# A change to a kernel

A Trainium2 kernel in raw Bass. Each change is traced through the code before it is run; then its result is given, and at the end why.

## The inputs

From the reference program:

~~~python
D_MODEL = 1024
BATCH = 1
SEQ = 512
DEPTH = 1
CHUNK = 64
Q_BLOCK = 128
ROPE_THETA = 500000.0
NORM_EPS = 1e-6
A_HEADS = 8
A_HEAD_DIM = 64
IDX_HEADS = 8
IDX_DIM = 64
TOPK_KEYS = 256
B_HEADS = 4
B_QK_DIM = 64
B_V_DIM = 2 * B_QK_DIM
ROT_DIM = A_HEAD_DIM // 4
N_EXPERTS = 32
TOP_EXPERTS = 4
D_EXPERT = 1024
SWIGLU_LIMIT = 7.0
SWIGLU_ALPHA = 1.702
MOE_BLOCK = 128
SPLITS = (A_HEADS * A_HEAD_DIM,
          A_HEAD_DIM,
          A_HEAD_DIM,
          IDX_HEADS * IDX_DIM,
          IDX_DIM,
          IDX_HEADS,
          B_HEADS * 2 * B_QK_DIM,
          B_HEADS * 2 * B_QK_DIM,
          B_HEADS * B_V_DIM)
D_IN = sum(SPLITS)
SPLIT_OFFSETS = np.cumsum(SPLITS)[:-1].tolist()
D_MIX = A_HEADS * A_HEAD_DIM + B_HEADS * B_V_DIM
kernel_name = 'hybrid_dsa_diffattn_moe_block'
_drawn_inputs = setup_inputs
def setup_inputs(seed: int = 0) -> dict:
    key = jax.random.key(seed)
    ks = jax.random.split(key, 24)
    f32 = jnp.float32
    L = DEPTH
    nrm = lambda k, shape, scale: jax.random.normal(k, shape, f32) * scale
    gain = lambda k, shape: 1.0 + 0.02 * jax.random.normal(k, shape, f32)
    x = jax.random.normal(ks[0], (BATCH, SEQ, D_MODEL), f32)
    offsets = jax.random.randint(ks[1], (BATCH, 1), 0, 4096) * CHUNK
    positions = (offsets + jnp.arange(SEQ)[None, :]).astype(jnp.int32)
    return {
        'x': x,
        'positions': positions,
        'g_attn': gain(ks[2], (L, D_MODEL)),
        'w_in': nrm(ks[3], (L, D_MODEL, D_IN), D_MODEL ** -0.5),
        'g_qa': gain(ks[4], (L, A_HEAD_DIM)),
        'g_ka': gain(ks[5], (L, A_HEAD_DIM)),
        'g_idx_k': gain(ks[6], (L, IDX_DIM)),
        'lambda_q1': nrm(ks[7], (L, B_QK_DIM), 0.1),
        'lambda_k1': nrm(ks[8], (L, B_QK_DIM), 0.1),
        'lambda_q2': nrm(ks[9], (L, B_QK_DIM), 0.1),
        'lambda_k2': nrm(ks[10], (L, B_QK_DIM), 0.1),
        'g_qb': gain(ks[11], (L, B_QK_DIM)),
        'g_kb': gain(ks[12], (L, B_QK_DIM)),
        'g_subln': gain(ks[13], (L, B_V_DIM)),
        'w_o': nrm(ks[14], (L, D_MIX, D_MODEL), D_MIX ** -0.5),
        'g_ffn': gain(ks[15], (L, D_MODEL)),
        'w_router': nrm(ks[16], (L, D_MODEL, N_EXPERTS), D_MODEL ** -0.5),
        'b_router': nrm(ks[17], (L, N_EXPERTS), 0.01),
        'w_gu': nrm(ks[18], (L, N_EXPERTS, D_MODEL, 2 * D_EXPERT), D_MODEL ** -0.5),
        'b_gu': nrm(ks[19], (L, N_EXPERTS, 2 * D_EXPERT), 0.02),
        'w_down': nrm(ks[20], (L, N_EXPERTS, D_EXPERT, D_MODEL), D_EXPERT ** -0.5),
        'b_down': nrm(ks[21], (L, N_EXPERTS, D_MODEL), 0.02),
    }
def setup_inputs(seed=0):
    import zlib
    import numpy as np
    out = dict(_drawn_inputs(seed))
    spreads = {}
    factors = {'g_qa': 4.275,
     'g_ka': 6.712,
     'lambda_k2': 12.84,
     'b_gu': 5.723,
     'b_down': 6.583,
     'b_router': 3.193,
     'g_kb': 2.79}
    for name, (base, spread) in spreads.items():
        noise = np.random.default_rng([zlib.crc32(name.encode()), seed]).standard_normal(out[name].shape)
        drawn = base * np.exp(spread * noise) if base else spread * noise
        out[name] = __import__('jax').numpy.asarray(drawn.astype(out[name].dtype))
    for name, factor in factors.items():
        out[name] = (out[name] * factor).astype(out[name].dtype)
    return out
~~~

## The kernel

This version passes the check below. Parts that the changes do not touch are left out, as marked.

~~~python
import math
from contextlib import ExitStack
import numpy as np
import concourse.bass as bass
from concourse import mybir
ALU = mybir.AluOpType
ACT = mybir.ActivationFunctionType
AX = mybir.AxisListType
F32 = mybir.dt.float32
F32R = mybir.dt.float32r
BF16 = mybir.dt.bfloat16
I32 = mybir.dt.int32
U32 = mybir.dt.uint32
P = 128
SEQ, D = 512, 1024
T = SEQ // P
KD = D // P
CHUNK = 64
ROPE_THETA = 500000.0
EPS = 1e-6
HA, HI, HB, HD = 8, 8, 4, 64
ROT = HD // 4
HALF = ROT // 2
TOPK = min(256, SEQ // 4)
E, TOPE, DE = 32, 4, 1024
LIMIT, ALPHA = 7.0, 1.702
LAM_INIT = 0.8 - 0.6 * math.exp(0.0)
FAR = 2 ** 14
INV_FREQ = np.array([ROPE_THETA ** (-j / ROT) for j in range(0, ROT, 2)]).astype(np.float32)
ROUND_BY = 1.5 * 2.0 ** 23
TWO_PI = (201 / 32, 253 / 128 * 2.0 ** -10, 2 * math.pi - 201 / 32 - 253 / 128 * 2.0 ** -10)
PI_BELOW = 3.1415925
MASKED = -1e30
TAKEN = -3e38
O_AQ, O_AK, O_AV, O_IQ = 0, 512, 576, 640
O_IK, O_IW, O_BQ, O_BK, O_BV = 1152, 1216, 1224, 1736, 2248
CHUNKS = [("iq", [(O_IQ, 512)]), ("kvi", [(O_IK, 72), (O_AK, 128)]), ("aq", [(O_AQ, 512)]),
          ("bq", [(O_BQ, 512)]), ("bk", [(O_BK, 512)]), ("bv", [(O_BV, 512)])]
CH = {c[0]: i for i, c in enumerate(CHUNKS)}
C_IW, C_AV = 64, 136
WO = len(CHUNKS)
WIDTH = [sum(n for _, n in c[1]) for c in CHUNKS] + [512, 512]
ITEMS = [(c, t) for c in range(len(CHUNKS)) for t in range(T) if not (CHUNKS[c][0] == "iq" and t == 0)]
ITEM_NO = {it: u for u, it in enumerate(ITEMS)}
ROUNDS_TOPK = TOPK // 8
PARTS = 4
ATTEND_AT = {14: 4, 15: 4, 16: 3, 17: 3, 18: 2, 20: 2, 21: 3, 22: 3}
def has_heads(u):
    return CHUNKS[ITEMS[u][0]][0] != "bv"
def keys_of(t):
    return P * (t + 1)
def unit(n):
    if n < 16:
        return n // 8, 8 + n % 8
    if n < 32:
        return (n - 16) // 8, n % 8
    return n // 16, n % 16
UNITS = 16 * T
NO = {unit(n): n for n in range(UNITS)}
def product_of(n):
    if not 0 <= n < UNITS:
        return None
    t, j = unit(n)
    if j < 8:
        return ("B", t, j // 2) if j % 2 else None
    return ("A", t, j - 8)
LATE = {13: [("mix_a", 0)], 21: [("mix_a", 1)],
# ... lines 68 to 84 left out
    def next_search(n):
        for _ in range(n):
            if search and ("iscore", search[0][1], HI - 1) in plan:
                plan.append(search.pop(0))
    def lower():
        split = [st[1] for st in plan if st[0] == "w_lo"]
        ready = [st[1] for st in plan if st[0] == "w_hi" and st[1] not in split]
        if plan[-1][0] == "w_hi":
            ready = ready[:-1]
        plan.extend(("w_lo", m) for m in ready[:1])
# ... lines 95 to 121 left out
        def back(d, keep=lambda name: name != "bv"):
            u = s - d
            return [u] if 0 <= u < n_items and keep(CHUNKS[ITEMS[u][0]][0]) else []
        def all_of(kind, us):
            for u in us:
                plan.append((kind, u))
        def not_bk(name):
            return name not in ("bk", "bv")
        def only_bk(name):
            return name == "bk"
# ... lines 132 to 163 left out
PLAN = make_plan()
def number(kinds, count=lambda st: 1):
    at, out = 0, {}
    for st in PLAN:
        if st[0] in kinds:
            out[st] = at
            at += count(st)
    out["all"] = at
    return out
def turns_in(st):
    if st[0] == "turn_heads":
        name = CHUNKS[ITEMS[st[1]][0]][0]
        return {"iq": 2, "aq": 2, "bq": 2, "kvi": 1, "bk": 4}[name]
    return {"turn_h": 1, "turn_p": 1, "turn_y": 2, "turn_x1": 2, "route": 1}[st[0]]
TURN = number(("turn_h", "turn_heads", "turn_p", "turn_y", "turn_x1", "route"), turns_in)
SPLIT = number(("turn_h", "turn_y"), turns_in)
SCORE = number(("iscore", "score"))
PROD = number(("turn_p",))
COMBO = number(("combine",))
REL_PRODS = 2 * HA + HB
HEADED = [u for u in range(len(ITEMS)) if has_heads(u)]
NORMED = [u for u in HEADED if CHUNKS[ITEMS[u][0]][0] != "iq"]
N_TOPK_SCORES = HI * (T - 1)
NG, ND = KD, KD // 2
NCH = NG + ND
PER_ROUND = NCH * E
RAW, HL = 8, 4
LEAD = 2
SIG_TOP = 1.0 / (1.0 + math.exp(-ALPHA * LIMIT))
DENSE_AT = [(0, 3), (0, 5), (1, 1), (1, 3)]
ROUNDS = SEQ // P
def build(nc, x, positions, g_attn, w_in, g_qa, g_ka, g_idx_k, lambda_q1, lambda_k1,
          lambda_q2, lambda_k2, g_qb, g_kb, g_subln, w_o, g_ffn, w_router, b_router,
          w_gu, b_gu, w_down, b_down, out):
    with ExitStack() as ctx:
        at = {"free": 16512}
        def place(name, shape, dt, offset=None):
            size = int(np.prod(shape[1:])) * mybir.dt.size(dt)
            size = -(-size // 32) * 32
            if offset is None:
                offset = at["free"]
                at["free"] += size
            return nc.alloc_sbuf_tensor_at(name, shape, dt, offset=offset).ap()
        def sem(name):
            return ctx.enter_context(nc.semaphore(name))
        base = at["free"]
        W0 = place("W0", [P, 2, KD, 512], F32R)
        QA = place("QA", [P, HA, SEQ], F32R)
        W1 = place("W1", [P, 2, KD, 512], F32R)
        HT = place("HT", [P, 2, KD, SEQ], F32R)
        QB = place("QB", [P, 2 * HB, SEQ], F32R)
        KAI = place("KAI", [P, 2, 2, SEQ], F32R)
        stk = place("stk", [P, 2, 8, P], F32R)
        WR = place("WR", [P, 4, 1024], F32)
        VB = place("VB", [P, T, 512], F32)
        VA = place("VA", [P, T, HD], F32)
# ... lines 220 to 228 left out
        KB = W0
        IQ = QB
        Ew = raw
        PT = sq
        y = WR[:, 0, :]
        def yA_of(t):
            return yA[:, t, :] if t < 2 else y[:, 0:512]
        def yB_of(t):
            return y[:, 0:512] if t == 1 else y[:, 512:1024]
        def heads_yB(t):
            return yB_of(t).rearrange("p (h d) -> p h d", h=HB)
        def y_block(t, k):
            return yA_of(t)[:, k * P:(k + 1) * P] if k < 4 else yB_of(t)[:, (k - 4) * P:(k - 3) * P]
# ... lines 242 to 246 left out
        GF = rel.rearrange("p a b -> p (a b)")
# ... lines 248 to 271 left out
        identb = place("identb", [P, P], BF16)
# ... lines 273 to 312 left out
        ones = place("ones", [P, P], BF16)
# ... lines 314 to 324 left out
        ps = ctx.enter_context(nc.psum_tensor("ps", [P, 8, 512], F32))
        S_BANK, TP_BANK, ACC, OB, OA = 0, 2, 4, 6, 7
        GU, DN, TP = 0, 4, 6
        hd = nc.dram_tensor("h_rows", (SEQ, D), F32).ap()
# ... lines 329 to 399 left out
        gate_ps = sem("gate_ps")
        gslot_ok = sem("gslot_ok")
# ... lines 402 to 424 left out
        def rows_of(t):
            return slice(t * P, (t + 1) * P)
        def bc(row):
            return row[0].partition_broadcast(P)
# ... lines 429 to 437 left out
        SMALL = 16 * len(small)
        def name_of(u):
            return CHUNKS[ITEMS[u][0]][0]
        def wbuf(c):
            return {WO: HT, WO + 1: W1}.get(c, (W0, W1)[c % 2])
        def part_of(m):
            c, q = m // 4, m % 4
            return wbuf(c)[:, :, :, rows_of(q)] if c == WO else wbuf(c)[:, :, 2 * q:2 * q + 2, 0:WIDTH[c]]
        def split_w_lo(eng, m):
            b = part_of(m)
            eng.wait_ge(w_hi, m + 1)
            eng.tensor_tensor(b[:, 1], piece(m), b[:, 0].bitcast(F32), ALU.subtract).then_inc(w_lo, 1)
        def wait_wbuf(eng, m):
            c = m // 4
            if c == WO:
                eng.wait_ge(projected, ITEM_NO[(CH["bv"], m % 4)] + 1)
            elif c == WO + 1:
                eng.wait_ge(projected, len(ITEMS))
            elif c >= 2:
                eng.wait_ge(projected, ITEM_NO[(c - 2, T - 1)] + 1)
        def piece(m):
            if m // 4 == WO:
                return WR[:, m % 4, :].rearrange("p (k n) -> p k n", k=KD)
            n = WIDTH[m // 4]
            return WR[:, m % 4, 0:2 * n].rearrange("p (k n) -> p k n", k=2)
        def wait_piece(eng, m):
            eng.wait_ge(piece_in[m % 4], 16 * sum(len(CHUNKS[j // 4][1]) if j // 4 < WO else 1
                                                  for j in range(m % 4, m + 1, 4)))
        def heads_of(u):
            r = raw[:, u % 4, :]
            if name_of(u) == "kvi":
                return 2, r[:, 0:144].rearrange("p (h d) -> p h d", h=2)[:, :, 0:HD]
            return 8, r.rearrange("p (h d) -> p h d", h=8)
        def is_key(u):
            return name_of(u) in ("kvi", "bk")
        def gain_of(u):
            if name_of(u) == "kvi":
                return gh[:, 3:5, :]
            return gh[:, 2:3, :].to_broadcast([P, 8, HD])
        def rope_tables(u):
            t = ITEMS[u][1]
            if name_of(u) in ("aq", "bq"):
                n = ("aq", "bq").index(name_of(u))
                return gtab[:, n, 0, t, :], gtab[:, n, 1, t, :]
            return cosr[:, t, :], sinr[:, t, :]
        def wait_raw(eng, u):
            v = u - 4
            if v >= 0 and has_heads(v):
                eng.wait_ge(heads_lo, HEADED.index(v) + 1)
        def wait_stack(eng, u):
            k = HEADED.index(u)
            last = k - 1 if is_key(u) or (k and is_key(HEADED[k - 1])) else k - 2
            if last >= 0:
                st = ("turn_heads", HEADED[last])
                eng.wait_ge(turned, TURN[st] + turns_in(st))
        def turned_heads(u, j):
            t = ITEMS[u][1]
            cols = rows_of(t)
            slot = HEADED.index(u) % 2
            name = name_of(u)
            if name == "kvi":
                return ([stk[:, c, h, :] for h in range(2) for c in range(2)], KAI[:, :, :, cols])
            if name == "bk":
                return ([stk[:, j // 2, 4 * (j % 2) + h, :] for h in range(4)],
                        KB[:, j // 2, :, :][:, 4 * (j % 2):4 * (j % 2) + 4, cols])
            dst = {"iq": IQ, "aq": QA, "bq": QB}[name]
            return [stk[:, slot, 4 * j + h, :] for h in range(4)], dst[:, 4 * j:4 * j + 4, cols]
        def tbank(g):
            return ps[:, TP_BANK + g % 2, :]
        def wait_bank(eng, g):
            if g >= 2:
                eng.wait_ge(turn_read[g % 2], g // 2)
        def wait_turns(eng, g):
            eng.wait_ge(turn_read[0], (g + 1) // 2)
            eng.wait_ge(turn_read[1], g // 2)
        def through(st):
            return TURN[st] + turns_in(st)
        def last_unit(pr):
            kind, t, h = pr
            return NO[(t, 2 * h + 1 if kind == "B" else 8 + h)]
        def e_of(n):
            if n < 16:
                return rel[:, 0, 256 * (n % 2):256 * (n % 2) + 256]
            return rel[:, 0, rows_of(n % 4)] if n < 24 else Ew[:, n % 4, :]
        def pt_of(st):
            i = PROD[st]
            return rel[:, 1, 256 * (i % 2):256 * (i % 2) + 256] if i < REL_PRODS else PT[:, i % 2, :]
        def e_in(pr):
            n = last_unit(pr)
            return e_of(n - 1 if pr[0] == "B" else n)
        def exp_no(n):
            return SCORE[("score", n)] + 1
        def combo_no(pr):
            return COMBO[("combine", pr)] + 1
        def values_no(which, t, h):
            return PROD[("turn_p", (which, t, h))] + 1
        def pv_bank(which, t):
            return OA if (which, t) in (("A", 0), ("B", 0), ("B", 2), ("B", 3)) else OB
        def is0(r):
            return isinstance(r, int) and r == 0
        def after(eng, s, value):
            if not (isinstance(value, int) and value <= 0):
                eng.wait_ge(s, value)
        def chunk_no(e, c):
            if c < NG:
                return c if e == 0 else NCH * e - ND + c
            return NCH * e + c + (2 * ND if e < E - 1 else 0)
        def chunks():
            for i in range(E + 1):
                for c in range(NG if i < E else 0):
                    yield i, c
                for c in range(NG, NCH if i else NG):
                    yield i - 1, c
        def done(r, e, c):
            return PER_ROUND * r + chunk_no(e, c) + 1
        def chunk_src(e, c):
            if c < NG:
                return w_gu[0, e, c * P:(c + 1) * P, :]
            return w_down[0, e].rearrange("(q j p) n -> q p j n", q=ND, j=2)[c - NG]
        def slot_ps(j):
            return ps[:, DN + j if j < 2 else TP + 1, 0:1]
        def gates_ps(j):
            return ps[:, DN + j if j < 2 else TP, 0:3]
        def a_of(e):
            return xT if e == E - 1 else aT
        def dn_bank(e):
            return GU if e == E - 1 else DN
        found_ps = ps[:, TP, 0:5]
        def load_chunk(eng, r, e, c):
            n = chunk_no(e, c)
            w = wraw[n % RAW]
            after(eng, chunk_lo, PER_ROUND * r + n - RAW + 1)
            eng.dma_start(w if c < NG else w.rearrange("p (j n) -> p j n", j=2), chunk_src(e, c)) \
               .then_inc(landed[n % RAW], 16)
        def split_hi(act, r, e, c):
            n = chunk_no(e, c)
            act.wait_ge(landed[n % RAW], 16 * (PER_ROUND // RAW * r + n // RAW + 1))
            after(act, chunk_used, PER_ROUND * r + n - HL + 1)
            act.activation(whl[:, n % HL, 0, :], wraw[n % RAW], ACT.Copy).then_inc(chunk_hi, 1)
        def split_lo(eng, r, e, c):
            n = chunk_no(e, c)
            eng.wait_ge(chunk_hi, done(r, e, c))
            eng.tensor_tensor(whl[:, n % HL, 1, :], wraw[n % RAW], whl[:, n % HL, 0, :].bitcast(F32),
                              ALU.subtract).then_inc(chunk_lo, 1)
        def more_rounds(eng, one_round):
            eng.wait_ge(counted, 1)
            most = eng.value_load(cnt[0:1, 0:1], min_val=0, max_val=SEQ)
            with eng.Fori(1, ROUNDS) as r:
                with eng.If(most > r * P):
                    one_round(r)
                eng.nop()
        block = ctx.enter_context(nc.Block())
        @block.sync
        def _(sp):
            for t in range(T):
                sp.dma_start(xs[:, t, :], x[0, rows_of(t), :]).then_inc(x_in[t], 16)
            for m in range(4 * (WO + 2)):
# ... lines 595 to 608 left out
                if m == 3:
                    for dst, row in small:
                        sp.dma_start(dst, row, allow_slow_non_contiguous=True).then_inc(small_in, 16)
            sp.wait_ge(values_ok, values_no("B", 0, HB - 1))
            sp.dma_start(GF, bc(g_ffn)).then_inc(gf_in, 16)
# ... lines 614 to 632 left out
            def stream(r):
                for e, c in chunks():
                    if not is0(r) or chunk_no(e, c) >= RAW:
                        load_chunk(sp, r, e, c)
# ... lines 637 to 640 left out
        def _(pool):
            steps = [0]
            def link(ins):
                steps[0] += 1
                ins.then_inc(pool_step, 1)
                pool.wait_ge(pool_step, steps[0])
# ... lines 647 to 653 left out
            link(pool.iota(iota, pattern=[[1, P]], base=0, channel_multiplier=0,
                           allow_small_or_imprecise_dtypes=True))
            link(pool.memset(ones, 1.0))
            link(pool.affine_select(out=tri, in_=ones, compare_op=ALU.is_gt, fill=0.0, base=0,
                                    pattern=[[1, P]], channel_multiplier=-1))
            link(pool.iota(tokf, pattern=[[0, 1]], base=0, channel_multiplier=1,
                           allow_small_or_imprecise_dtypes=True))
            link(pool.memset(tokg, 0.0))
            link(pool.tensor_copy(tokg[:, :, :, 3], tokf.unsqueeze(2).to_broadcast([P, T, E + 1])))
            for t in range(T):
                link(pool.memset(tokg[:, t, :, 4], float(P * t - FAR)))
# ... lines 665 to 672 left out
            for st in PLAN:
# ... lines 674 to 684 left out
                elif st[0] == "mix_norm":
                    pool.wait_ge(yroot, st[1] + 1)
                    yB = heads_yB(st[1])
                    link(pool.tensor_tensor(yB, yB, rstd[:, 4, 0:HB].unsqueeze(2)
                                            .to_broadcast([P, HB, 2 * HD]), ALU.mult))
                    pool.tensor_tensor(yB, yB, gsub.unsqueeze(1).to_broadcast([P, HB, 2 * HD]), ALU.mult) \
                        .then_inc(yb_ok, 1)
                elif st[0] == "biases":
# ... lines 693 to 704 left out
            def gather(r, j):
                pool.wait_ge(idx_ok, E * r + j + 1)
                after(pool, xT_ps, 2 * E * r + 2 * max(j - 1, 0))
                if not is0(r):
                    pool.tensor_tensor(passed[:, j:j + 1], zero, zero, ALU.add).then_inc(passed_ok, 1)
                pool.indirect_dma_start(xg[j % 2], None, hd, bass.IndirectOffsetOnAxis(ap=idx[:, j:j + 1], axis=0),
                                        bounds_check=SEQ - 1, oob_is_err=False).then_inc(gathered[j % 2], 16)
            def scatter(r, e):
                pool.wait_ge(yrow_ok, T + E * r + e + 1)
                pool.wait_ge(scattered, 16 * (T + E * r + e))
                if not is0(r):
                    pool.tensor_tensor(passed[:, E + e:E + e + 1], zero, zero, ALU.add).then_inc(passed_ok, 1)
                pool.indirect_dma_start(out[0], bass.IndirectOffsetOnAxis(ap=idx[:, e:e + 1], axis=0),
                                        ysb, None, bounds_check=SEQ - 1, oob_is_err=False,
                                        compute_op=ALU.add).then_inc(scattered, 16)
            def add_dense(t):
                pool.wait_ge(yrow_ok, t + 1)
                after(pool, scattered, 16 * t)
                pool.dma_start(out[0, rows_of(t), :], ysb, accum_op=ALU.add).then_inc(scattered, 16)
            def pool_round(r):
                gather(r, 0)
                gather(r, 1)
                for i in range(E + 2):
                    if is0(r) and i == 0:
                        add_dense(0)
                    if is0(r) and i == 1:
                        for t in range(1, T):
                            add_dense(t)
                    if i >= 2:
                        scatter(r, i - 2)
                    if i + 2 < E:
                        gather(r, i + 2)
                if not is0(r):
                    pool.wait_ge(passed_ok, 2 * E * r)
                    pool.wait_ge(scattered, 16 * (T + E * r + E))
# ... lines 740 to 742 left out
        def _(act):
            act.dma_start(gcol, g_attn[0].rearrange("(k p) -> p k", p=P), allow_slow_non_contiguous=True) \
               .then_inc(gcol_in, 16)
            act.dma_start(gfcol, g_ffn[0].rearrange("(k p) -> p k", p=P), allow_slow_non_contiguous=True) \
               .then_inc(gfcol_in, 16)
            for t in range(T):
# ... lines 749 to 751 left out
            for st in PLAN:
# ... lines 753 to 783 left out
                elif kind == "heads_hi":
# ... lines 785 to 789 left out
                    if is_key(u):
                        act.activation(stk[:, 0, 0:n, :].rearrange("p h (c d) -> p h c d", c=2),
                                       view.unsqueeze(2).to_broadcast([P, n, 2, HD]), ACT.Copy) \
                           .then_inc(heads_hi, 1)
                    else:
# ... lines 795 to 809 left out
                elif kind == "iscore":
                    v, w = SCORE[st], keys_of(st[1])
                    act.wait_ge(score_ps, v + 1)
                    if v >= 2:
                        act.wait_ge(rel_used, v - 1)
                    act.activation(rel[:, v % 2, 0:w], ps[:, S_BANK + v % 2, 0:w], ACT.Relu) \
                       .then_inc(score_read, 1)
                elif kind == "score":
# ... lines 818 to 836 left out
                    if t >= 2 and j == 8:
                        act.wait_ge(y_ok, t - 1)
                    act.activation(e_of(n)[:, 0:w], ps[:, S_BANK + v % 2, 0:w], ACT.Exp,
                                   bias=nmax[:, t % 2, j:j + 1], accum_out=lsum[:, t % 2, j:j + 1]) \
                       .then_inc(score_read, 1)
# ... lines 842 to 850 left out
                elif kind == "mix_b":
# ... lines 852 to 858 left out
                    if t >= 2:
                        act.wait_ge(turned, through(("turn_y", 0 if t == 2 else t - 1)))
                    yB, bank = heads_yB(t), pv_bank("B", t)
                    for h in range(HB):
                        by = rl[:, t % 2, 2 * h:2 * h + 1]
                        act.activation(yB[:, h, :], ps[:, bank, rows_of(h)], ACT.Copy, scale=by)
                        ins = act.activation(ps[:, bank, rows_of(h)], ps[:, bank, rows_of(h)], ACT.Square,
                                             scale=by, accum_out=ss[:, 4, h:h + 1])
                    ins.then_inc(y_squared, 1)
# ... lines 868 to 906 left out
            def slots(r, j):
                after(act, gate_ps, E * r + j - 1)
                after(act, slots_ok, E * r + j)
                for t in range(T):
                    ins = act.activation(ohd[:, t, :], iota, ACT.Abs, bias=rank[:, t, j:j + 1], scale=-1.0)
                ins.then_inc(ohd_ok, 1)
                act.wait_ge(ohd_ok, (E - 2) * r + j - 1)
                act.activation(oh[:, j % 2], ohd, ACT.Relu, bias=1.0, scale=-1.0).then_inc(slots_ok, 1)
            def pick_gu(r, e):
                after(act, bias_mm, E * r + e)
                act.activation(sel_gu, pick[:, e:e + 1].to_broadcast([P, P]), ACT.Copy).then_inc(pick_ok, 1)
            def turn_g_hi():
                act.wait_ge(gT_ps, 1)
                act.activation(gT[:, 0, :], ps[0:2 * E, TP, :], ACT.Copy).then_inc(gT_hi, 1)
            def dense_rows(t):
                act.wait_ge(dense_ps, t + 1)
                after(act, scattered, 16 * t)
                act.activation(ysb.rearrange("p (a n) -> p a n", a=2), ps[:, DN:DN + 2, :], ACT.Copy) \
                   .then_inc(yrow_ok, 1)
            def turn_x_hi(r, j):
                after(act, chunk_used, PER_ROUND * r if j == 0 else done(r, j - 1, NG - 1))
                for b in range(2):
                    act.wait_ge(xT_ps, 2 * E * r + 2 * j + b + 1)
                    act.activation(xT[:, 0, 4 * b:4 * b + 4, :],
                                   ps[:, TP + b, :].rearrange("p (k n) -> p k n", k=4), ACT.Copy) \
                       .then_inc(xT_hi, 1)
            def turn_a_hi(r, e):
                if e == E - 1:
                    act.wait_ge(chunk_used, done(r, e, NG - 1))
                else:
                    after(act, chunk_used, PER_ROUND * r if e == 0 else done(r, e - 1, NCH - 1))
                for b in range(2):
                    act.wait_ge(aT_ps, 2 * E * r + 2 * e + b + 1)
                    act.activation(a_of(e)[:, 0, 4 * b:4 * b + 4, :],
                                   ps[:, TP + b, :].rearrange("p (k n) -> p k n", k=4), ACT.Copy) \
                       .then_inc(aT_hi, 1)
            def sigmoid(r, e):
                act.wait_ge(chunk_used, done(r, e, NG - 1))
                after(act, act_ok, E * r + e)
                act.activation(acts[:, 0, :].rearrange("p (a n) -> p a n", a=2), ps[:, GU:GU + 2, :], ACT.Sigmoid,
                               scale=ALPHA).then_inc(sig_ok, 1)
            def y_rows(r, e):
                act.wait_ge(chunk_used, done(r, e, NCH - 1))
                act.wait_ge(gslot_ok, E * r + e + 1)
                act.wait_ge(scattered, 16 * (T + E * r + e))
                act.activation(ysb.rearrange("p (a n) -> p a n", a=2), ps[:, dn_bank(e):dn_bank(e) + 2, :], ACT.Copy,
                               scale=gslot[:, e:e + 1]).then_inc(yrow_ok, 1)
            def act_round(r):
                pick_gu(r, 0)
                if is0(r):
                    split_hi(act, 0, 0, 2)
                    split_hi(act, 0, 0, 3)
                turn_x_hi(r, 0)
                for c in range(HL if is0(r) else 0, NG):
                    split_hi(act, r, 0, c)
                    if is0(r) and c == 4:
                        turn_g_hi()
                    if is0(r) and c == 7:
                        dense_rows(0)
                    if c == 5:
# ... lines 967 to 973 left out
                for i in range(1, E):
                    for c in range(LEAD if i == 1 else 0, NG):
# ... lines 976 to 982 left out
                        if c == 6:
                            if i + 1 < E:
                                pick_gu(r, i + 1)
                        if is0(r) and i == 1 and c in (2, 5, 7):
                            dense_rows((2, 5, 7).index(c) + 1)
                    for c in range(NG, NCH - 1):
# ... lines 989 to 1003 left out
        def _(dve):
            steps = [0]
            def link(ins):
                steps[0] += 1
                ins.then_inc(dve_step, 1)
                dve.wait_ge(dve_step, steps[0])
            dve.wait_ge(x_sum, T)
            dve.tensor_scalar(ss[:, 4, 0:T], ss[:, 3, 0:T], 1.0 / D, EPS, ALU.mult, ALU.add).then_inc(x_mean, 1)
            for st in PLAN:
# ... lines 1013 to 1040 left out
                elif kind == "norm" and st[1] in NORMED:
# ... lines 1042 to 1044 left out
                    dve.wait_ge(rooted, k + 1)
                    ins = dve.tensor_tensor(view, view, rstd[:, k % 4, 0:n].unsqueeze(2).to_broadcast([P, n, HD]),
                                            ALU.mult)
                    if is_key(u):
# ... lines 1049 to 1051 left out
                elif kind == "rope":
# ... lines 1053 to 1058 left out
                    def over_heads(table):
                        return table.unsqueeze(1).to_broadcast([P, n, table.shape[-1]])
                    cos_, sin_ = rope_tables(u)
                    dve.tensor_tensor(rp[:, 0, 0:n, :], view[:, :, 0:ROT], over_heads(cos_), ALU.mult)
# ... lines 1063 to 1105 left out
                elif kind == "score":
# ... lines 1107 to 1109 left out
                    if t >= 2 and j == 0:
                        dve.wait_ge(score_read, exp_no(NO[(t - 2, 7)]))
                    dve.tensor_reduce(nmax[:, t % 2, j:j + 1], ps[:, S_BANK + v % 2, 0:keys_of(t)], AX.X,
                                      ALU.max, negate=True).then_inc(max_ok, 1)
                elif kind == "combine":
                    _, t, h = pr = st[1]
# ... lines 1116 to 1133 left out
                elif kind == "mix_a":
# ... lines 1135 to 1139 left out
                    dve.tensor_tensor(yA_of(t).rearrange("p (h d) -> p h d", h=HA),
                                      ps[:, pv_bank("A", t), :].rearrange("p (h d) -> p h d", h=HA),
                                      rlA.unsqueeze(2).to_broadcast([P, HA, HD]), ALU.mult) \
                       .then_inc(y_ok, 1)
                elif kind == "turn_y":
# ... lines 1145 to 1151 left out
                elif kind == "setup":
# ... lines 1153 to 1176 left out
                    for n in range(2):
                        def over_rows(g):
                            return g.unsqueeze(1).to_broadcast([P, T, g.shape[-1]])
                        dve.tensor_tensor(gtab[:, n, 0], cosr, over_rows(gh[:, n, 0:ROT]), ALU.mult)
                        dve.tensor_tensor(gtab[:, n, 1, :, 0:HALF], sinr[:, :, 0:HALF],
# ... lines 1182 to 1186 left out
                    dve.wait_ge(gfcol_in, 16)
                    dve.tensor_tensor(wrt, wrt, gfcol.unsqueeze(2).to_broadcast([P, KD, E]), ALU.mult) \
                       .then_inc(wrt_ok, 1)
                elif kind == "biases":
# ... lines 1191 to 1222 left out
                elif kind == "route":
# ... lines 1224 to 1231 left out
                    link(dve.tensor_copy(idxf[:, t, :], idx8[:, t, 0:TOPE]))
                    link(dve.tensor_tensor(one_t, iota[:, 0:E].unsqueeze(1).to_broadcast([P, TOPE, E]),
                                           idxf[:, t, :].unsqueeze(2).to_broadcast([P, TOPE, E]), ALU.is_equal))
                    link(dve.tensor_reduce(selm[:, t, :], one_t.rearrange("p k e -> p e k"), AX.X, ALU.add))
                    dve.tensor_copy(selb[:, t, :], selm[:, t, :]).then_inc(picked, 1)
            link(dve.memset(rank, -1.0))
            dve.tensor_tensor(gate, top8[:, :, 0:TOPE], top8[:, :, 0:1].to_broadcast([P, T, TOPE]),
                              ALU.subtract).then_inc(gates_in, 1)
            dve.wait_ge(rank_ps, 1)
# ... lines 1241 to 1243 left out
            def most_rows():
                link(dve.tensor_reduce(cmax, ps[:, TP + 1, T * E:(T + 1) * E], AX.X, ALU.max))
                dve.tensor_copy(cnt, cmax).then_inc(counted, 1)
            def spread_gates():
                dve.wait_ge(gates_exp, 1)
                link(dve.tensor_reduce(gsum, gate, AX.X, ALU.add))
                link(dve.reciprocal(gsum, gsum))
                link(dve.tensor_tensor(gate, gate, gsum.unsqueeze(2).to_broadcast([P, T, TOPE]), ALU.mult))
                link(dve.tensor_tensor(one.rearrange("p t k e -> p (t k) e"),
                                       iota[:, 0:E].unsqueeze(1).to_broadcast([P, T * TOPE, E]),
                                       idxf.rearrange("p t k -> p (t k)").unsqueeze(2)
                                       .to_broadcast([P, T * TOPE, E]), ALU.is_equal))
                link(dve.tensor_tensor(onek.rearrange("p t k e -> p (t k) e"),
                                       one.rearrange("p t k e -> p (t k) e"),
                                       gate.rearrange("p t k -> p (t k)").unsqueeze(2)
                                       .to_broadcast([P, T * TOPE, E]), ALU.mult))
                link(dve.tensor_reduce(gden, onek.rearrange("p t k e -> p t e k"), AX.X, ALU.add))
                dve.tensor_copy(gdup, gden.unsqueeze(2).to_broadcast([P, T, 2, E])).then_inc(gdup_ok, 1)
                dve.wait_ge(gdup_ok, 1)
                for n in range(3):
# ... lines 1264 to 1269 left out
            def first_slots(r, j):
                if j == 0 and is0(r):
                    dve.wait_ge(routed, 1)
                elif j == 0:
                    dve.wait_ge(round_step, r)
                for t in range(T):
                    ins = dve.tensor_scalar(oh[:, j, t, :], iota, rank[:, t, j:j + 1], None, ALU.is_equal)
                ins.then_inc(slots_ok, 1)
            def slot_rows(r, j):
                if j < 2:
                    dve.wait_ge(idx_ps, 2 * r + j + 1)
                    dve.tensor_scalar(idx[:, j:j + 1], slot_ps(j), float(FAR), None, ALU.add) \
                       .then_inc(idx_ok, 1)
                else:
                    dve.wait_ge(gate_ps, E * r + j + 1)
                    dve.tensor_scalar(idx[:, j:j + 1], found_ps[:, 3:4], found_ps[:, 4:5], float(FAR), ALU.add, ALU.add) \
                       .then_inc(idx_ok, 1)
            def slot_gates(r, j):
                dve.wait_ge(gate_ps, E * r + j + 1)
                dve.tensor_reduce(gslot[:, j:j + 1], gates_ps(j) if j < 2 else found_ps[:, 0:3], AX.X, ALU.add) \
                   .then_inc(gslot_ok, 1)
            def turn_x_lo(r, j):
                for b in range(2):
                    dve.wait_ge(xT_hi, 2 * E * r + 2 * j + b + 1)
                    dve.tensor_tensor(xT[:, 1, 4 * b:4 * b + 4, :],
                                      ps[:, TP + b, :].rearrange("p (k n) -> p k n", k=4),
                                      xT[:, 0, 4 * b:4 * b + 4, :].bitcast(F32), ALU.subtract) \
                       .then_inc(xT_lo, 1)
            def turn_g_lo():
                dve.wait_ge(gT_hi, 1)
                dve.tensor_tensor(gT[:, 1, :], ps[0:2 * E, TP, :], gT[:, 0, :].bitcast(F32),
                                  ALU.subtract).then_inc(gT_lo, 1)
            def turn_a_lo(r, e):
                for b in range(2):
                    dve.wait_ge(aT_hi, 2 * E * r + 2 * e + b + 1)
                    dve.tensor_tensor(a_of(e)[:, 1, 4 * b:4 * b + 4, :],
                                      ps[:, TP + b, :].rearrange("p (k n) -> p k n", k=4),
                                      a_of(e)[:, 0, 4 * b:4 * b + 4, :].bitcast(F32), ALU.subtract) \
                       .then_inc(aT_lo, 1)
            def lin(r, e):
                dve.wait_ge(chunk_used, done(r, e, NG - 1))
                dve.tensor_scalar(acts[:, 1, :].rearrange("p (a n) -> p a n", a=2), ps[:, GU + 2:GU + 4, :],
                                  LIMIT + 1.0, 1.0 - LIMIT, ALU.min, ALU.max).then_inc(lin_ok, 1)
            def activate(r, e):
                dve.wait_ge(sig_ok, E * r + e + 1)
                dve.wait_ge(lin_ok, E * r + e + 1)
                dve.scalar_tensor_tensor(out=acts[:, 1, :], in0=acts[:, 0, :], scalar=SIG_TOP, in1=acts[:, 1, :],
                                         op0=ALU.min, op1=ALU.mult).then_inc(prod_ok, 1)
                dve.wait_ge(prod_ok, E * r + e + 1)
                after(dve, aT_ps, 2 * E * r + 2 * e)
                dve.scalar_tensor_tensor(out=acts[:, 2, :].rearrange("p (a n) -> p a n", a=2),
                                         in0=ps[:, GU:GU + 2, :], scalar=LIMIT,
                                         in1=acts[:, 1, :].rearrange("p (a n) -> p a n", a=2),
                                         op0=ALU.min, op1=ALU.mult).then_inc(act_ok, 1)
            def dve_round(r):
                if not is0(r):
                    dve.wait_ge(gate_ps, E * r)
                    dve.wait_ge(scattered, 16 * (T + E * r))
# ... lines 1328 to 1331 left out
                slot_rows(r, 1)
                if is0(r):
                    most_rows()
                    spread_gates()
                    split_lo(dve, 0, 0, 0)
                turn_x_lo(r, 0)
                for c in range(1 if is0(r) else 0, NG):
                    split_lo(dve, r, 0, c)
                    if c == 1:
                        slot_gates(r, 0)
                        slot_gates(r, 1)
                    if is0(r) and c == 4:
                        turn_g_lo()
                slot_rows(r, 2)
                slot_gates(r, 2)
                for c in range(LEAD):
                    split_lo(dve, r, 1, c)
                lin(r, 0)
                activate(r, 0)
                turn_x_lo(r, 1)
                for i in range(1, E):
                    for c in range(LEAD if i == 1 else 0, NG):
                        split_lo(dve, r, i, c)
                        if c == 4:
                            turn_a_lo(r, i - 1)
                    for c in range(NG, NCH - 1):
                        split_lo(dve, r, i - 1, c)
                        if c == NG + 1 and i + 2 < E:
                            slot_rows(r, i + 2)
                            slot_gates(r, i + 2)
                    lin(r, i)
                    if i + 1 < E:
                        turn_x_lo(r, i + 1)
                    activate(r, i)
                    split_lo(dve, r, i - 1, NCH - 1)
                split_lo(dve, r, E - 1, NG)
                split_lo(dve, r, E - 1, NG + 1)
                turn_a_lo(r, E - 1)
                split_lo(dve, r, E - 1, NG + 2)
                split_lo(dve, r, E - 1, NG + 3)
            dve_round(0)
            more_rounds(dve, dve_round)
        @block.tensor
        def _(pe):
            def three(dst, a, b, k_first, k_last):
                pe.matmul(dst, a[0], b[0], start=k_first, stop=False)
                pe.matmul(dst, a[0], b[1], start=False, stop=False)
                return pe.matmul(dst, a[1], b[0], start=False, stop=k_last)
            def keep_warm(n):
                for _ in range(n):
                    pe.matmul(ps[:, S_BANK, :], identb, ones.unsqueeze(1).to_broadcast([P, T, P]), start=True, stop=True)
            def turn(g, sources):
                wait_bank(pe, g)
                for j, s_ in enumerate(sources):
                    ins = pe.transpose(tbank(g)[:, j * P:(j + 1) * P], s_, ident)
                ins.then_inc(turned, 1)
            pe.wait_ge(const, 1)
            for t in range(T):
                pe.wait_ge(x_in[t], 16)
            for st in PLAN:
                kind = st[0]
                if kind == "turn_h":
                    turn(TURN[st], [xs[:, t, st[1] * P:(st[1] + 1) * P] for t in range(T)])
                elif kind == "proj":
                    _, u, part = st
                    c, t = ITEMS[u]
                    if u == 0 and part == 0:
                        wait_turns(pe, KD)
                    if u >= 2 and part == 0:
                        pe.wait_ge(raw_ok, u - 1)
                    dst = ps[:, ACC + u % 2, 0:WIDTH[c]]
                    for k in range(KD // PARTS * part, KD // PARTS * (part + 1)):
                        if k % 2 == 0:
                            pe.wait_ge(w_lo, 4 * c + k // 2 + 1)
                        ins = three(dst, [HT[:, a, k, rows_of(t)] for a in range(2)],
                                    [wbuf(c)[:, b, k, 0:WIDTH[c]] for b in range(2)], k == 0, k == KD - 1)
                    if part == PARTS - 1:
                        ins.then_inc(projected, 1)
                elif kind == "turn_heads":
                    u = st[1]
                    pe.wait_ge(heads_lo, HEADED.index(u) + 1)
                    for j in range(turns_in(st)):
                        turn(TURN[st] + j, [s_.bitcast(F32) for s_ in turned_heads(u, j)[0]])
                elif kind == "iscore":
                    _, t, h = st
                    v, w = SCORE[st], keys_of(t)
                    if h == 0:
                        wait_turns(pe, through(("turn_heads", ITEM_NO[(CH["kvi"], t)])))
                    if v >= 2:
                        pe.wait_ge(score_read, v - 1)
                    dst = ps[:, S_BANK + v % 2, 0:w]
                    pe.matmul(dst, IQ[:, h, rows_of(t)], KAI[:, 0, 0, 0:w], start=True, stop=False)
                    pe.matmul(dst, IQ[:, h, rows_of(t)], KAI[:, 0, 1, 0:w], start=False, stop=True) \
                      .then_inc(score_ps, 1)
                elif kind == "score":
                    n, v = st[1], SCORE[st]
# ... lines 1428 to 1431 left out
                    pe.wait_ge(score_read, v - 1)
                    dst = ps[:, S_BANK + v % 2, 0:w]
                    if j < 8:
                        q, keys = QB[:, j, rows_of(t)], [KB[:, a, j, 0:w] for a in range(2)]
                    else:
                        q, keys = QA[:, j - 8, rows_of(t)], [KAI[:, 1, a, 0:w] for a in range(2)]
                    pe.matmul(dst, q, keys[0], start=True, stop=False)
                    if j < 8 or t == 0:
                        pe.matmul(dst[:, w - P:w], identb, causal, start=False, stop=False)
                    else:
                        if j == 8:
                            pe.wait_ge(mask_ok, t)
                        pe.matmul(dst, identb, maskA[t], start=False, stop=False)
                    pe.matmul(dst, q, keys[1], start=False, stop=True).then_inc(score_ps, 1)
                elif kind == "turn_p":
                    pr = st[1]
# ... lines 1448 to 1475 left out
                elif kind == "turn_y":
                    t = st[1]
                    if t == T - 1:
                        keep_warm(9)
                    pe.wait_ge(y_ok, t + 1)
                    pe.wait_ge(yb_ok, t + 1)
# ... lines 1482 to 1494 left out
                elif kind == "turn_x1":
                    t = st[1]
                    if t == T - 1:
                        keep_warm(4)
                    pe.wait_ge(x1_ok, t + 1)
                    for j in range(2):
                        turn(TURN[st] + j, [x1[:, (4 * j + k) * P:(4 * j + k + 1) * P] for k in range(4)])
                elif kind == "route":
# ... lines 1503 to 1510 left out
                    ins.then_inc(turned, 1)
            keep_warm(10)
            pe.wait_ge(picked, T)
            for t in range(T):
                dst = ps[:, TP + 1, t * E:(t + 1) * E]
                for b in range(t):
                    pe.matmul(dst, ones, selb[:, b, :], start=(b == 0), stop=False)
                pe.matmul(dst, tri, selb[:, t, :], start=(t == 0), stop=True)
            for b in range(T):
                ins = pe.matmul(ps[:, TP + 1, T * E:(T + 1) * E], ones, selb[:, b, :], start=(b == 0),
                                stop=(b == T - 1))
            ins.then_inc(rank_ps, 1)
            def find(r, j):
                pe.wait_ge(slots_ok, E * r + j + 1)
                dst = slot_ps(j)
                for t in range(T):
                    pe.matmul(dst, oh[:, j % 2, t, :], tokg[:, t, j, 3:4], start=(t == 0), stop=False)
                    ins = pe.matmul(dst, oh[:, j % 2, t, :], tokg[:, t, j, 4:5], start=False,
                                    stop=(t == T - 1))
                ins.then_inc(idx_ps, 1)
            def find_gates(r, j):
                if is0(r) and j == 0:
                    pe.wait_ge(gates_ok, 1)
                for t in range(T):
                    ins = pe.matmul(gates_ps(j), oh[:, j % 2, t, :], tokg[:, t, j, 0:3],
                                    start=(t == 0), stop=(t == T - 1))
                ins.then_inc(gate_ps, 1)
            def find_both(r, j):
                pe.wait_ge(slots_ok, E * r + j + 1)
                for t in range(T):
                    ins = pe.matmul(found_ps, oh[:, j % 2, t, :], tokg[:, t, j, :],
                                    start=(t == 0), stop=(t == T - 1))
                ins.then_inc(gate_ps, 1)
            def turn_x(r, j):
                if j:
                    pe.wait_ge(gslot_ok, E * r + min(j + 2, E))
                after(pe, aT_lo, 2 * E * r + 2 * max(j - 1, 0))
                pe.wait_ge(gathered[j % 2], 16 * (E // 2 * r + j // 2 + 1))
                for b in range(2):
                    for k in range(4):
                        ins = pe.transpose(ps[:, TP + b, k * P:(k + 1) * P],
                                           xg[j % 2][:, (4 * b + k) * P:(4 * b + k + 1) * P], ident)
                    ins.then_inc(xT_ps, 1)
            def turn_a(r, e):
                pe.wait_ge(act_ok, E * r + e + 1)
                for b in range(2):
                    for k in range(4):
                        ins = pe.transpose(ps[:, TP + b, k * P:(k + 1) * P],
                                           acts[:, 2, (4 * b + k) * P:(4 * b + k + 1) * P], ident)
                    ins.then_inc(aT_ps, 1)
            def turn_g():
                pe.wait_ge(gdup_ok, 1)
                for t in range(T):
                    ins = pe.transpose(ps[0:2 * E, TP, rows_of(t)], gdup[:, t].rearrange("p a e -> p (a e)"), ident)
                ins.then_inc(gT_ps, 1)
            def dense_bias(t):
                pe.wait_ge(gT_lo, 1)
                after(pe, yrow_ok, t)
                for q in range(2):
                    cols = slice(2 * DE + 512 * q, 2 * DE + 512 * q + 512)
                    for a in range(2):
                        ins = pe.matmul(ps[:, DN + q, :], gT[:, a, rows_of(t)], bgs[0:2 * E, cols],
                                        start=(a == 0), stop=(a == 1))
                ins.then_inc(dense_ps, 1)
            def chunk_products(r, e, c, a, banks):
                pe.wait_ge(chunk_lo, done(r, e, c))
                nj = len(a[0])
                w = whl[:, chunk_no(e, c) % HL].rearrange("p s (j n) -> p s j n", j=nj)
                last = c in (NG - 1, NCH - 1)
                for j in range(nj):
                    for n, (x_, b) in enumerate(((0, 0), (0, 1), (1, 0))):
                        for q, bank in enumerate(banks):
                            ins = pe.matmul(bank, a[x_][j], w[:, b, j, 512 * q:512 * q + 512],
                                            start=c == NG and j == 0 and n == 0,
                                            stop=last and j == nj - 1 and n == 2)
                ins.then_inc(chunk_used, 1)
            def gate_up_bias(r, i):
                banks = [ps[:, GU + q, :] for q in range(4)]
                pe.wait_ge(pick_ok, E * r + i + 1)
                after(pe, act_ok, E * r + i)
                for q, bank in enumerate(banks):
                    ins = pe.matmul(bank, sel_gu, bgs[:, 512 * q:512 * q + 512], start=True, stop=False)
                ins.then_inc(bias_mm, 1)
            def gate_up(r, i):
                banks = [ps[:, GU + q, :] for q in range(4)]
                if i:
                    gate_up_bias(r, i)
                pe.wait_ge(xT_lo, 2 * E * r + 2 * i + 2)
                for c in range(NG):
                    chunk_products(r, i, c, [[xT[:, a, c, :]] for a in range(2)], banks)
                    if c == 0 and i:
                        turn_a(r, i - 1)
                    if is0(r) and i == 0 and c == 0:
                        turn_g()
                    if is0(r) and (i, c) in DENSE_AT:
                        dense_bias(DENSE_AT.index((i, c)))
                    if c == 5 and i + 2 < E:
                        after(pe, aT_lo, 2 * E * r + 2 * i)
                        find_both(r, i + 2)
            def down(r, e):
                banks = [ps[:, dn_bank(e) + q, :] for q in range(2)]
                if e == E - 1:
                    pe.wait_ge(act_ok, E * r + E)
                else:
                    pe.wait_ge(yrow_ok, T + E * r + e)
                pe.wait_ge(aT_lo, 2 * E * r + 2 * e + 2)
                for c in range(NG, NCH):
                    k = 2 * (c - NG)
                    chunk_products(r, e, c, [[a_of(e)[:, a, k + j, :] for j in range(2)] for a in range(2)], banks)
                    if e == E - 2 and c == NG + 1:
                        turn_a(r, E - 1)
            def pe_round(r):
                if is0(r):
                    keep_warm(8)
                    pe.wait_ge(routed, 1)
                else:
                    pe.wait_ge(aT_lo, 2 * E * r)
                    pe.wait_ge(act_ok, E * r)
                    pe.wait_ge(yrow_ok, T + E * r)
                find(r, 0)
                find(r, 1)
                if is0(r):
                    pe.wait_ge(bg_ok, 2)
                    keep_warm(14)
                gate_up_bias(r, 0)
                pe.wait_ge(counted, 1)
                turn_x(r, 0)
                for j in range(2):
                    pe.wait_ge(idx_ok, E * r + j + 1)
                    find_gates(r, j)
                gate_up(r, 0)
                turn_x(r, 1)
                for i in range(1, E):
                    gate_up(r, i)
                    if i + 1 < E:
                        turn_x(r, i + 1)
                    down(r, i - 1)
                down(r, E - 1)
            pe_round(0)
            more_rounds(pe, pe_round)
_INS = ['x', 'positions', 'g_attn', 'w_in', 'g_qa', 'g_ka', 'g_idx_k', 'lambda_q1', 'lambda_k1',
        'lambda_q2', 'lambda_k2', 'g_qb', 'g_kb', 'g_subln', 'w_o', 'g_ffn', 'w_router', 'b_router',
        'w_gu', 'b_gu', 'w_down', 'b_down']
_OUTS = [((1, SEQ, D), 'float32')]
def kernel(**inputs):
    import concourse.bacc as _bacc
    from concourse.bass_utils import run_bass_kernel_spmd as _run
    nc = _bacc.Bacc("TRN2", target_bir_lowering=False, num_devices=1)
    arrays, args = {}, []
    for name in _INS:
        a = np.ascontiguousarray(inputs[name])
        arrays[f"in_{name}_dram"] = a
        args.append(nc.dram_tensor(f"in_{name}_dram", a.shape, mybir.dt.from_np(a.dtype), kind="ExternalInput").ap())
    for i, (shape, dtype) in enumerate(_OUTS):
        dt = mybir.dt.from_np(np.dtype(dtype))
        args.append(nc.dram_tensor(f"out_{i}_dram", shape, dt, kind="ExternalOutput").ap())
    build(nc, *args)
    r = _run(nc, [arrays], core_ids=[0])
    return r.results[0]["out_0_dram"]
~~~

## The check

Each version is built for the chip and then run in the instruction-level simulator with its race detector on. The run must end, and the outputs must be finite and agree with the reference within bounds. A version can fail by a data race, a semaphore race, a deadlock, NaN or inf, wrong values, a read of memory that it has not written, or a refusal by the build. The simulator fills memory that was never written with NaN and refuses most reads of bytes that still belong to an earlier tile.

## Change 1, to the kernel above

~~~diff
--- before.py
+++ after.py
@@ -1631,13 +1631,15 @@
                 find(r, 1)
                 if is0(r):
                     pe.wait_ge(bg_ok, 2)
-                    keep_warm(14)
-                gate_up_bias(r, 0)
+                    keep_warm(18)
                 pe.wait_ge(counted, 1)
                 turn_x(r, 0)
                 for j in range(2):
                     pe.wait_ge(idx_ok, E * r + j + 1)
                     find_gates(r, j)
+                if is0(r):
+                    keep_warm(5)
+                gate_up_bias(r, 0)
                 gate_up(r, 0)
                 turn_x(r, 1)
                 for i in range(1, E):
~~~

### Trace

1. The diff has one hunk in `pe_round`, read in three pieces.
 - `keep_warm(14)` becomes `keep_warm(18)`: PSUM bank 0 (`S_BANK`), reading `identb` and `ones`.
 - `gate_up_bias(r, 0)` leaves its place before the `counted` wait: banks 0-3 (`GU`), `sel_gu`, `bgs`, waits on `pick_ok` and `act_ok`, increment of `bias_mm`.
 - After the two `find_gates`, `keep_warm(5)` is added for round 0 only, then `gate_up_bias(r, 0)`, directly before `gate_up(r, 0)`.

2. `keep_warm(18)`. Each call is `pe.matmul(ps[:, S_BANK, :], identb, ..., start=True, stop=True)`, 512 fp32 columns, one whole bank. Four more copies sit where fourteen already ran, with the same operands and no semaphore. Could a reader of bank 0 still be active? The last ones are the attention score readers. `turn_y` waits on `y_ok` and `yb_ok`, and `picked` and `routed` come later still. The position relative to those waits has not moved.

3. `keep_warm(5)` against the bias sum. Does it erase a partial sum? Bank 0 is also `GU`, so this call after the bias matmul would clear or overwrite it. The new order is `keep_warm(5)`, then `gate_up_bias(r, 0)` with `start=True, stop=False` on banks 0-3, then `chunk_products`. There `start=c == NG and j == 0 and n == 0` is False for c = 0..7, so the products add to the bias. Matmuls complete in program order by the Trainium skill's tensor engine page, so warm-up data is replaced first. Nothing between the bias and chunk 0 touches banks 0-3: `turn_x` writes 6 and 7, and `find_gates` writes 4 and 5 in columns 0:3; both now precede the bias anyway.

4. Operands of the late `keep_warm(5)`. Could `ones` or `identb` be overlaid by then? Both are placed with no `offset`, so each takes fresh space behind the large tiles. W0 through VA alone occupy about 169 KiB ahead of them. The late streaming tiles sum roughly as follows: `wraw` near 64 KiB (8 x 8 KiB), `whl` 64 KiB (4 x 2 x 8 KiB). Their exact placement lines are left out, so no byte claim is made. However, the first weight loads into `wraw` are issued by SP independently of the PE's bias matmul, so the move opens no new ordering there unless a tile overlays `ones`; no printed line does that.

5. Correction to step 4's scope: the data read by `keep_warm` is irrelevant to values, since bank 0 is restarted by the bias. A write racing that read would matter, and the printed lines show none.

6. Deadlock by the later `bias_mm`. Who waits for it? `pick_gu(r, e)` does `after(act, bias_mm, E * r + e)`. For (0, 0) the value is 0 and no wait is emitted. For (1, 0) it is 32, reached by the 32 bias calls of round 0. ACT then runs `split_hi` 2 and 3 and `turn_x_hi(r, 0)`, needing `xT_ps` 1 and 2. Those come from `turn_x(0, 0)`, which needs `gathered[0]` at 16 and `counted`; neither comes from the bias. `find_gates` needs `idx_ok` 1 and 2 (DVE after `idx_ps`) and `gates_ok`. `spread_gates` is partly left out; its visible wait is `gates_exp`, and the PE was already waiting for its result before any `gate_up`. `pick_gu(0, 1)` needs `bias_mm` 1, and its line is left out. The printed frame puts left-out lines at `c == 5`, after `turn_x_hi`. The PE reaches the bias without anything from there.

7. Ordering lost by moving `pick_ok`. Previously `turn_x(r, 0)` followed `pe.wait_ge(pick_ok, E * r + 1)`, which covered all earlier ACT work. Does `turn_x` need it for banks 6 and 7? In round 0 the last content of bank 7 is the ranks and counts, read by DVE; `counted` comes from `most_rows`, the last read. ACT's `mix_b` reads of 6 and 7 are covered through `y_squared`, `yroot`, `yb_ok` and the PE's `yb_ok` wait. For r = 1, `aT_lo` at 64, `act_ok` at 32 and `yrow_ok` at 36 are waited on first, and `find` takes `slots_ok` from DVE. DVE issues that after its last bank 6 reads. `find_gates` rewrites banks 4 and 5 only after `idx_ok`.

8. Bias inputs at the later point. `sel_gu` is protected: `pick_gu(r, 1)` cannot overwrite it before `bias_mm` E*r + 1. `bgs` stays behind `bg_ok` >= 2. Readers of GU are `sigmoid`, `lin` and `activate`, which wait for `chunk_used` at c = 7, after the bias. The middle trips i = 1..31 still call `gate_up_bias` inside `gate_up`; i = 0 has exactly one call, so the count stays 32 per round.

9. Forecast: a pass. The riskiest new access is `keep_warm(5)` on bank 0, closed by `gate_up_bias` restarting banks 0-3 with `start=True` right after it. The lost `pick_ok` order before `turn_x` comes next, closed by `counted`. Some residual risk lies in left-out lines.

Verdict before the run: it passes the check (chance of passing: 93 in 100).

### Result

The version passed the check. It also gave the right result on a Trainium2 chip.

## Why change 1 passed

A near version failed with a data race:

~~~text
PsumBankConflict: PSUM bank conflict (core 0): DVE READ(ps) and the earlier PE WRITE(ps) both use PSUM bank 4, partitions 0-31, and nothing orders them: the earlier instruction is PE instruction #1623 and engine DVE is only synchronized with PE instructions through #1611.
Prior Instruction I-16967 :  PE Matmult out=[dt.float32@ps_set+2048:[[4096, 128], [1, 512]]] in=[dt.bfloat16@ones_139_set:[[128, 128], [0, 4], [1, 128]], dt.bfloat16@identb_98_set:[[128, 128], [1, 128]]] start_tensor_calc=True stop_tensor_calc=True tile_size=(128, 128) tile_position=(0, 0) 
[cut]
~~~

From that version to this one:

~~~diff
--- before.py
+++ after.py
@@ -1378,7 +1378,7 @@
                 pe.matmul(dst, a[0], b[1], start=False, stop=False)
                 return pe.matmul(dst, a[1], b[0], start=False, stop=k_last)
-            def keep_warm(n, bank=S_BANK):
+            def keep_warm(n):
                 for _ in range(n):
-                    pe.matmul(ps[:, bank, :], identb, ones.unsqueeze(1).to_broadcast([P, T, P]), start=True, stop=True)
+                    pe.matmul(ps[:, S_BANK, :], identb, ones.unsqueeze(1).to_broadcast([P, T, P]), start=True, stop=True)
             def turn(g, sources):
                 wait_bank(pe, g)
@@ -1596,6 +1596,4 @@
                 if i:
                     gate_up_bias(r, i)
-                elif is0(r):
-                    keep_warm(8, DN)
                 pe.wait_ge(xT_lo, 2 * E * r + 2 * i + 2)
                 for c in range(NG):
@@ -1634,6 +1632,5 @@
                 if is0(r):
                     pe.wait_ge(bg_ok, 2)
-                    keep_warm(14)
-                gate_up_bias(r, 0)
+                    keep_warm(18)
                 pe.wait_ge(counted, 1)
                 turn_x(r, 0)
@@ -1641,4 +1638,7 @@
                     pe.wait_ge(idx_ok, E * r + j + 1)
                     find_gates(r, j)
+                if is0(r):
+                    keep_warm(5)
+                gate_up_bias(r, 0)
                 gate_up(r, 0)
                 turn_x(r, 1)
~~~

The easiest place to break was the warm-up put between `find_gates` and the first chunk products. This version sends it to `S_BANK`, bank 0. Behind it, `gate_up_bias(r, 0)` restarts banks 0 to 3 with `start=True`. `sigmoid` and `lin` read those banks only after `chunk_used`, so the dummy product is neither summed nor read.

The near version ran `keep_warm(8, DN)` there, which is bank 4. `find_gates(0, 0)` had just written `gates_ps(0)` in that bank and raised `gate_ps`. DVE's `slot_gates(0, 0)` waits only for that increment, so PE instruction #1623 was ordered neither before nor after the read. The message names a `ones`/`identb` Matmult on bank 4 and says DVE is synchronized only through #1611. The reader is likely `slot_gates(0, 0)`, as the message does not name its instruction.

The rule is in the message and on the skill's PSUM page: accesses by two engines to one bank and quadrant need an order. The delayed bias starves nobody: the first `pick_gu` emits no `bias_mm` wait, and `turn_x` and `find_gates` do not use `sel_gu`.

The trace in hindsight. The forecast was right. Step 3 decided it, with step 8 for the readers.
Step 6, "its visible wait is `gates_exp`": `spread_gates` also prints `dve.wait_ge(gdup_ok, 1)`, which its own preceding copy meets.
Step 8, "Readers of GU are `sigmoid`, `lin` and `activate`": `y_rows(r, 31)` also reads banks 0 and 1, since `dn_bank(31)` is `GU`; the wait `yrow_ok` >= 36 covers it before round 1.
Step 9, "closed by `counted`": the ACT reads in banks 6 and 7 are also covered by step 7's `yb_ok`.
Step 4 left open whether an unprinted tile overlays `ones`, and step 6 met a left-out `pick_gu(0, 1)`; the pass settles both for this input.

To carry over. When dummy matmuls are added to keep TensorE busy, check which PSUM bank they write and whether another engine still has an unordered read there. A bank that the next real group restarts with `start=True`, and whose readers wait for that group, is safe for 128-row dummies like these once the other engines' earlier reads and writes of it are ordered before them and it holds no partial sum still in use.
